# A change to a kernel

A Trainium2 kernel in Tile for eight cores. Each change is traced through the code before it is run; then its result is given, and at the end why.

## The inputs

From the reference program:

~~~python
D_MODEL = 1024
BATCH = 1
SEQ = 1024
DEPTH = 1
GRID_W = 64
WIN_R = 8
WIN_C = 16
NA_HEADS = 8
NA_HEAD_DIM = D_MODEL // 16
NA_WIDTH = NA_HEADS * NA_HEAD_DIM
GLA_HEADS = 4
GLA_DK = D_MODEL // 16
GLA_DV = D_MODEL // 8
GLA_KEY_WIDTH = GLA_HEADS * GLA_DK
GLA_VAL_WIDTH = GLA_HEADS * GLA_DV
GLA_RANK = 16
GLA_TAU = 16.0
HGRN_HEADS = 4
HGRN_DK = 128
HGRN_DV = D_MODEL // 8
HGRN_KEY_WIDTH = HGRN_HEADS * HGRN_DK
HGRN_VAL_WIDTH = HGRN_HEADS * HGRN_DV
CHUNK = 16
N_BRANCHES = 3
PROJ_SIZES = (NA_WIDTH, NA_WIDTH, NA_WIDTH,
              GLA_KEY_WIDTH, GLA_KEY_WIDTH, GLA_VAL_WIDTH, GLA_VAL_WIDTH, 2 * GLA_RANK,
              HGRN_KEY_WIDTH, 2 * HGRN_KEY_WIDTH, HGRN_VAL_WIDTH, HGRN_VAL_WIDTH,
              N_BRANCHES * D_MODEL)
PROJ_WIDTH = sum(PROJ_SIZES)
FFN_HIDDEN = ((8 * D_MODEL // 3 + 255) // 256) * 256
N_MOD = 6
RMS_EPS = 1e-6
NEG_INF = -1e30
F_FLOOR = 1e-30
kernel_name = 'hybrid_na_gla_hgrn2_encoder'
_drawn_inputs = setup_float32
def setup_float32(seed: int = 0) -> dict:
    key = jax.random.key(0)
    ks = jax.random.split(key, 24)
    nrm = lambda k, shape, scale: jax.random.normal(k, shape, jnp.float32) * scale
    return {
        'x': nrm(ks[0], (BATCH, SEQ, D_MODEL), 1.0),
        'c': nrm(ks[1], (BATCH, D_MODEL), 1.0),
        'w_ada': nrm(ks[2], (DEPTH, D_MODEL, N_MOD * D_MODEL), D_MODEL ** -0.5),
        'b_ada': nrm(ks[3], (DEPTH, N_MOD * D_MODEL), 0.02),
        'norm1_w': 1.0 + nrm(ks[4], (DEPTH, D_MODEL), 0.02),
        'w_in': nrm(ks[5], (DEPTH, D_MODEL, PROJ_WIDTH), D_MODEL ** -0.5),
        'na_rpb': nrm(ks[6], (DEPTH, NA_HEADS, 2 * WIN_R - 1, 2 * WIN_C - 1), 0.1),
        'gla_lr_up': nrm(ks[7], (DEPTH, 2, GLA_RANK, GLA_KEY_WIDTH), GLA_RANK ** -0.5),
        'gla_lr_bias': nrm(ks[8], (DEPTH, 2, GLA_KEY_WIDTH), 0.02),
        'gla_norm_w': 1.0 + nrm(ks[9], (DEPTH, GLA_DV), 0.02),
        'hgrn_lb_logits': nrm(ks[10], (DEPTH, 2 * HGRN_KEY_WIDTH), 1.0),
        'hgrn_norm_w': 1.0 + nrm(ks[11], (DEPTH, HGRN_DV), 0.02),
        'w_proj_na': nrm(ks[12], (DEPTH, NA_WIDTH, D_MODEL), NA_WIDTH ** -0.5),
        'w_proj_gla': nrm(ks[13], (DEPTH, GLA_VAL_WIDTH, D_MODEL), GLA_VAL_WIDTH ** -0.5),
        'w_proj_hgrn': nrm(ks[14], (DEPTH, HGRN_VAL_WIDTH, D_MODEL), HGRN_VAL_WIDTH ** -0.5),
        'w_out': nrm(ks[15], (DEPTH, D_MODEL, D_MODEL), D_MODEL ** -0.5),
        'norm2_w': 1.0 + nrm(ks[16], (DEPTH, D_MODEL), 0.02),
        'w_ffn_gate': nrm(ks[17], (DEPTH, D_MODEL, FFN_HIDDEN), D_MODEL ** -0.5),
        'w_ffn_up': nrm(ks[18], (DEPTH, D_MODEL, FFN_HIDDEN), D_MODEL ** -0.5),
        'w_ffn_down': nrm(ks[19], (DEPTH, FFN_HIDDEN, D_MODEL), FFN_HIDDEN ** -0.5),
        'final_norm_w': 1.0 + nrm(ks[20], (D_MODEL,), 0.02),
    }
def setup_float32(seed=0):
    import zlib
    import numpy as np
    out = dict(_drawn_inputs(seed))
    spreads = {}
    factors = {'norm1_w': 4.489,
     'na_rpb': 79.175,
     'gla_lr_bias': 22.076,
     'gla_norm_w': 25.45,
     'hgrn_norm_w': 26.31,
     'norm2_w': 17.354,
     'final_norm_w': 24.605}
    for name, (base, spread) in spreads.items():
        noise = np.random.default_rng([zlib.crc32(name.encode()), seed]).standard_normal(out[name].shape)
        drawn = base * np.exp(spread * noise) if base else spread * noise
        out[name] = __import__('jax').numpy.asarray(drawn.astype(out[name].dtype))
    for name, factor in factors.items():
        out[name] = (out[name] * factor).astype(out[name].dtype)
    return out
def setup_inputs():
    return {k: jnp.asarray(v).astype(jnp.bfloat16) for k, v in setup_float32(0).items()}
~~~

## The kernel

This version passes the check below. Parts that the changes do not touch are left out, as marked.

~~~python
import numpy as np
import ml_dtypes
import concourse.bass as bass
from concourse import libnrt, mybir
from concourse.kernels.custom_comms.mesh import (
    tile_mesh_allgather_device,
    tile_mesh_alltoall_device,
)
BF = mybir.dt.bfloat16
F32 = mybir.dt.float32
U8 = mybir.dt.uint8
AF = mybir.ActivationFunctionType
OP = mybir.AluOpType
AX = mybir.AxisListType
CORES = ("core_a", "core_b", "hbm")
ALL = [list(range(8))]
D = 1024
FH = 2816
def input_shard_spec():
    return {
        "na_rpb": (None, CORES, None, None),
    }
def _consts():
# ... lines 24 to 26 left out
    for d in range(2):
        cc = c if d == 0 else 63 - c
        cs = np.clip(cc - 8, 0, 48)
        for base, n, d0 in ((0, 896, -3), (896, 640, -2)):
            j = np.arange(n)
            delta, rk, kc = j // 128 + d0, (j % 128) // 64, j % 64
            kcc = kc if d == 0 else 63 - kc
            ok = (kcc[None] >= cs[:, None]) & (kcc[None] < cs[:, None] + 16)
            if base:
                diff = 2 * delta[None] + rk[None] - rq[:, None]
                lo, hi = (-4, 3) if d == 0 else (-3, 4)
                ok &= (diff >= lo) & (diff <= hi)
            dm[d, :, base : base + n] = np.where(ok, 3.0e38, -1e30)
# ... lines 40 to 44 left out
    lm = np.zeros((128, 6, 32), np.uint8)
    jj, ii = (p % 32)[:, None], np.arange(32)[None]
    lm[:, 0] = jj == ii
    for n in range(5):
# ... lines 49 to 52 left out
    b = ml_dtypes.bfloat16
    return (
        dm.astype(b),
        np.concatenate([eye, rev, f64], 1).astype(b),
        perm.astype(b),
        lm.reshape(128, 192),
        eye,
    )
def kernel(tc, ins, outs):
    nc = tc.nc
    V, S, G, T, SP = nc.vector, nc.scalar, nc.gpsimd, nc.tensor, nc.sync
    out = outs[0]
    dm, ij, perm, lm, eyef = _consts()
    dm_d = nc.inline_tensor(dm, name="c_dm")
    ij_d = nc.inline_tensor(ij, name="c_ij")
    perm_d = nc.inline_tensor(perm, name="c_perm")
    lm_d = nc.inline_tensor(lm, name="c_lm")
    eye_d = nc.inline_tensor(eyef, name="c_eye")
    mod_g = nc.dram_tensor("mod_g", [4096], F32)
    rp_d = nc.dram_tensor("rp_d", [640], BF)
    pid = nc.partition_id()
    rev = pid // 4
    h4 = pid % 4
    w_in = ins["w_in"][0]
    wv = w_in.rearrange("(k p) n -> p k n", p=128)
    from contextlib import ExitStack
    es = ExitStack()
    with es:
        cst = es.enter_context(tc.sbuf_pool(name="cst", bufs=1))
        pp = es.enter_context(tc.psum_pool(name="pp", bufs=1))
        def bank(dt=F32, n=512):
            return pp.tile([128, n], dt, tag="a", bufs=4, name="ps_a")
        def bank2():
            return pp.tile([128, 1024], F32, tag="s2", bufs=2, name="ps_s2")
        NB = 13
        wpool = es.enter_context(tc.sbuf_pool(name="wst", bufs=NB))
        cnt = {"alloc": 0, "rel": 0}
        def slot_tile():
            assert cnt["alloc"] - NB < cnt["rel"], "slot still in use"
            cnt["alloc"] += 1
            return wpool.tile([128, 4096], BF, tag="w", name="w")
        half = cst.tile([128, 16], F32, name="half")
        G.memset(half[:], -0.5)
        dmy = cst.tile([128, 1], F32, name="dmy")
        G.memset(dmy[:], 1.0)
        early = es.enter_context(ExitStack())
        ep = early.enter_context(tc.sbuf_pool(name="early", bufs=1, side="right"))
        wa = slot_tile()[:, 0:2048].rearrange("p (k n) -> p k n", k=8)
        xr = [slot_tile()[:].rearrange("p (t n) -> p t n", t=4) for _ in range(2)]
        xT = [slot_tile()[:].rearrange("p (k n) -> p k n", k=8) for _ in range(2)]
        wfA = slot_tile()[:].rearrange("p (k n) -> p k n", k=8)
        wfB = slot_tile()[:, 0 : 8 * 336].rearrange("p (k n) -> p k n", k=8)
        wa2 = slot_tile()[:].rearrange("p (k n) -> p k n", k=8)
        wav = ins["w_ada"][0].rearrange("(k p) n -> p k n", p=128)
        man = tc.manual_schedule()
        man.__enter__()
        c8 = ep.tile([8, 128], BF, name="c8")
        SP.dma_start(out=c8[:], in_=ins["c"][0].rearrange("(k p) -> k p", p=128))
        for i in range(2):
            (S if i else SP).dma_start(
                out=wa[:, 4 * i : 4 * i + 4, :], in_=wav[:, 4 * i : 4 * i + 4, bass.ds(pid * 256, 256)]
            )
        idj = cst.tile([128, 384], BF, name="idj")
        G.dma_start(out=idj[:], in_=ij_d[:, :])
        I, J, F64 = idj[:, 0:128], idj[:, 128:256], idj[:, 256:384]
        ba = ep.tile([1, 256], BF, name="ba")
        G.dma_start(out=ba[:], in_=ins["b_ada"][:, bass.ds(pid * 256, 256)])
        eyeF = cst.tile([128, 128], F32, name="eyeF")
        eye8 = eyeF[0:8, 0:8]
        G.dma_start(out=eyeF[:], in_=eye_d[:, :])
        pm = cst.tile([128, 128], BF, name="pm")
        G.dma_start(out=pm[:], in_=perm_d[bass.ds(rev, 1), :, :].rearrange("o p n -> p (o n)"))
        nst = cst.tile([16, 128], BF, name="nst")
        G.dma_start(out=nst[0:8, :], in_=ins["norm1_w"][0].rearrange("(k p) -> k p", p=128))
        G.dma_start(out=nst[8:16, :], in_=ins["norm2_w"][0].rearrange("(k p) -> k p", p=128))
        rp = ep.tile([1, 2, 640], BF, name="rp")
# ... lines 129 to 132 left out
        def load_x(t):
            row = rev * (7 - 2 * t) + t
            return SP.dma_start(out=xr[t // 4][:, t % 4, :], in_=x[bass.ds(row * 128, 128), :])
        for t in range(8):
            load_x(t)
        th = ep.tile([8, 128], F32, name="th")
        ca8 = ep.tile([8, 128], BF, name="ca8")
        S.activation(out=th[:], in_=c8[:], func=AF.Sigmoid)
        V.tensor_tensor(out=ca8[:], in0=th[:], in1=c8[:], op=OP.mult)
        psb = bank(BF, 1024)
        T.transpose(out=psb[:, 0:8], in_=ca8[:], identity=idj[0:8, 0:8])
        ca = cst.tile([128, 8], BF, name="ca")
        V.tensor_copy(out=ca[:], in_=psb[:, 0:8])
        ml = ep.tile([1, 256], F32, name="ml")
        ps0 = bank()
        for k in range(8):
            T.matmul(ps0[0:1, 0:256], lhsT=ca[:, k : k + 1], rhs=wa[:, k, :], start=k == 0, stop=k == 7)
        cnt["rel"] = 1
        gate = V.tensor_tensor(out=ml[:], in0=ps0[0:1, 0:256], in1=ba[:], op=OP.add)
        mrow = ep.tile([8, 256], F32, name="mrow")
        tile_mesh_allgather_device(tc, mrow[:], ml[:], "R p f -> S (R p) f", replica_groups=ALL)
        def after(inst, dep):
            tc.add_manual_dep(
                inst.ins, dep.ins.name,
                mybir.DependencyInfo(mybir.DependencyClass.Sync, mybir.DependencyReason.DATA),
                reason="bulk loads stay behind the modulation exchange",
            )
# ... lines 160 to 171 left out
        xo = cst.tile([128, D], BF, name="xo")
# ... lines 173 to 178 left out
        ssq = ep.tile([128, 16], F32, name="ssq")
        rst = ep.tile([128, 16], F32, name="rst")
        def rstd(dst, src, n, eps=1e-6):
            G.tensor_scalar(out=src, in0=src, scalar1=1.0 / n, scalar2=eps, op0=OP.mult, op1=OP.add)
            G.tensor_tensor(out=dst, in0=src, in1=half[:, 0 : src.shape[1]], op=OP.pow)
        junk = ep.tile([128, D], BF, name="junk")
        xoT = ep.tile([128, 8, 128], BF, name="xoT")
        junk2 = xoT[:].rearrange("p k n -> p (k n)")
        def sumsq(eng, src, col):
            if eng is S:
                S.activation(out=junk[:], in_=src, func=AF.Square, accum_out=ssq[:, col : col + 1])
            else:
                V.scalar_tensor_tensor(
                    out=junk2, in0=src, scalar=1.0, in1=src, op0=OP.mult, op1=OP.mult,
                    accum_out=ssq[:, col : col + 1],
                )
        xoT = ep.tile([128, 8, 128], BF, name="xoT")
        def dgm(col, pmat):
            dg = ep.tile([128, 128], BF, name="dg", bufs=4)
            V.tensor_scalar_mul(out=dg[:], in0=pmat, scalar1=rst[:, col : col + 1])
            return dg
        def tmm(src, dg):
            pss = []
            for g in range(2):
                ps = bank() if g else bank2()
                for kk in range(4):
                    k = g * 4 + kk
                    T.matmul(
                        ps[:, kk * 128 : kk * 128 + 128],
                        lhsT=src[:, k * 128 : k * 128 + 128], rhs=dg[:], start=True, stop=True,
                    )
                pss.append(ps)
            return pss
        def evac(pss, col, dst):
            for g in range(2):
                i = pss[g][:, 0:512].rearrange("p (k n) -> p k n", k=4)
                if g == 0 or col % 4 == 3:
                    S.copy(out=dst(g), in_=i)
                else:
                    V.tensor_copy(out=dst(g), in_=i)
        def xsrc(t):
            return xo[:] if t == 8 else xr[t // 4][:, t % 4, :]
        def stats(*grp):
            for t in grp:
                sumsq(S if t % 2 else V, xsrc(t), t)
            rstd(rst[:, grp[0] : grp[-1] + 1], ssq[:, grp[0] : grp[-1] + 1], D)
        def xdst(t):
            return lambda g: xT[t // 4][:, g * 4 : g * 4 + 4, (t % 4) * 128 : (t % 4) * 128 + 128]
        hT = xT
        def modulate(hf):
            for k in range(8):
                if k % 8 in (3, 6, 7):
                    S.activation(out=hT[hf][:, k, :], in_=xT[hf][:, k, :], func=AF.Identity,
                                 scale=A1[:, k : k + 1], bias=ab[:, k : k + 1])
                else:
                    V.tensor_scalar(out=hT[hf][:, k, :], in0=xT[hf][:, k, :], scalar1=A1[:, k : k + 1],
                                    scalar2=ab[:, k : k + 1], op0=OP.mult, op1=OP.add)
        rfl = rp[:, 0, 64:529]
        rfa = rfl.ap
# ... lines 238 to 253 left out
        lmk = cst.tile([128, 192], U8, name="lmk")
        G.dma_start(out=lmk[:], in_=lm_d[:, :])
        lru = cst.tile([16, 64], BF, name="lru")
# ... lines 257 to 262 left out
        lrb16 = cst.tile([128, 1], BF, name="lrb16")
# ... lines 264 to 271 left out
        nwb = cst.tile([128, 256], BF, name="nwb")
        G.dma_start(out=nwb[:, 0:128], in_=ins["gla_norm_w"][0:1, :].partition_broadcast(128))
        G.dma_start(out=nwb[:, 128:256], in_=ins["hgrn_norm_w"][0:1, :].partition_broadcast(128))
        ab = cst.tile([128, 48], F32, name="ab")
        nwc = cst.tile([128, 16], F32, name="nwc")
        A1 = cst.tile([128, 8], F32, name="A1")
        A2 = cst.tile([128, 8], F32, name="A2")
        psb = bank(BF, 1024)
        T.transpose(out=psb[:, 0:16], in_=nst[:], identity=idj[0:16, 0:16])
        V.tensor_copy(out=nwc[:], in_=psb[:, 0:16])
        ps = bank()
        for j in range(2):
            T.transpose(out=ps[:, j * 8 : j * 8 + 8], in_=mrow[:, j * 128 : j * 128 + 128], identity=eye8)
        V.tensor_copy(out=ab[:, 0:16].rearrange("p (r j) -> p j r", j=2),
                      in_=ps[:, 0:16].rearrange("p (j r) -> p j r", j=2))
        V.scalar_tensor_tensor(out=A1[:], in0=ab[:, 8:16], scalar=1.0, in1=nwc[:, 0:8], op0=OP.add, op1=OP.mult)
# ... lines 288 to 295 left out
        Gt = cst.tile([128, D], BF, name="Gt")
        braw = Gt[:, 0:896]
        msk = cst.tile([128, 1536], BF, name="msk")
# ... lines 299 to 311 left out
        hoT = cst.tile([128, 8, 128], BF, name="hoT")
        def own():
            evac(tmm(xo[:], d8), 8, lambda g: xoT[:, g * 4 : g * 4 + 4, :])
            for k in range(8):
                G.tensor_scalar(out=hoT[:, k, :], in0=xoT[:, k, :], scalar1=A1[:, k : k + 1],
                                scalar2=ab[:, k : k + 1], op0=OP.mult, op1=OP.add)
# ... lines 318 to 322 left out
        for c0 in [5664 + 512 * j for j in range(5)] + [2560, 5152, 8224]:
# ... lines 324 to 332 left out
        for j0 in range(0, 22, 4):
            nj = min(4, 22 - j0)
            specs.append((dv[:, j0 : j0 + nj, :], nj, D))
        wts = []
        def pump():
            while len(wts) < len(specs) and cnt["alloc"] - NB < cnt["rel"]:
                src, k, n = specs[len(wts)]
                t = slot_tile()[:, 0 : k * n].rearrange("p (k n) -> p k n", k=k)
                SP.dma_start(out=t, in_=src)
                wts.append(t)
        def release(n=1):
            cnt["rel"] += n
            pump()
        lin = es.enter_context(ExitStack())
        lp = lin.enter_context(tc.sbuf_pool(name="lin", bufs=1, reuse_waits="tile"))
        W = (1024, 512)
        qr = [lp.tile([128, W[b]], BF, name=f"qr{b}") for b in range(2)]
        qP = [lp.tile([128, W[b]], BF, name=f"qP{b}") for b in range(2)]
        kS = [lp.tile([128, W[b]], BF, name=f"kS{b}") for b in range(2)]
        Tl = [{1 << n: lp.tile([128, W[b] >> n], F32, name=f"T{b}_{n}") for n in range(8)} for b in range(2)]
        S32 = [lp.tile([128, 256], BF, name=f"S32{b}") for b in range(2)]
        PT = [lp.tile([128, 8, 128], BF, name=f"PT{b}") for b in range(2)]
        vt = lp.tile([128, 8, 336], BF, name="vt")
# ... lines 356 to 358 left out
        send = cst.tile([128, 8, 320], BF, name="send")
        qz = lp.tile([128, D], BF, name="qz")
        kq = lp.tile([128, D], BF, name="kq")
        G.memset(qz[0:64, :], 0.0)
        lrb = cst.tile([128, 1], F32, name="lrb")
        nwh = cst.tile([128, 256], F32, name="nwh")
        def proj(c0, hf):
            ps = bank()
            for k in range(8):
                T.matmul(ps[:], lhsT=wfA[:, k, c0 : c0 + 128], rhs=hT[hf][:, k, :], start=k == 0, stop=k == 7)
            return ps
        ml2 = cst.tile([1, 512], F32, name="ml2")
        ba2 = cst.tile([1, 512], BF, name="ba2")
        G.dma_start(out=ba2[:], in_=ins["b_ada"][:, bass.ds(2048 + pid * 512, 512)])
        mrow2 = cst.tile([8, 512], F32, name="mrow2")
        a = Tl[0][1]
        def hgrn_mm(hf):
            return proj(0, hf), proj(128, hf)
        def hgrn_post(hf, pss):
            sl = slice(hf * 512, hf * 512 + 512)
            ps = pss[0]
            sg = lp.tile([128, 512], F32, tag="sg", name="sg", bufs=2)
            S.activation(out=sg[:], in_=ps[:], func=AF.Sigmoid)
            V.tensor_scalar_max(out=a[:, sl], in0=sg[:], scalar1=1e-30)
            S.activation(out=kS[0][:, sl], in_=ps[:], func=AF.Sigmoid, scale=-1.0)
            ps = pss[1]
            sg = lp.tile([128, 512], F32, tag="sg", name="sg", bufs=2)
            S.activation(out=sg[:], in_=ps[:], func=AF.Sigmoid)
            V.tensor_tensor(out=qr[0][:, sl], in0=ps[:], in1=sg[:], op=OP.mult)
            V.tensor_tensor(out=qP[0][:, sl], in0=qr[0][:, sl], in1=a[:, sl], op=OP.mult)
        def vproj(c):
            ps = bank()
            for k in range(8):
                T.matmul(ps[:, 0:336], lhsT=hT[c // 4][:, k, (c % 4) * 128 : (c % 4) * 128 + 128],
                         rhs=wfB[:, k, :], start=k == 0, stop=k == 7)
            S.copy(out=vt[:, c, :], in_=ps[:, 0:336])
        def prt(br, c):
            return slice(0, 128) if br == 0 else slice(c // 4 * 64, c // 4 * 64 + 64)
        def qc(src, br, c):
            b0 = c * 128 if br == 0 else (c % 4) * 128
            return src[br][prt(br, c), b0 : b0 + 128]
        def kc(br, c):
            return qc(kS, br, c)
        def lbank(br, w):
            ps = bank2() if br else bank()
            off = lambda c: c // 4 * 512 + c % 4 * w if br else c * w
            if br:
                v = ps[:].rearrange("p (g x) -> p g x", g=2)[:, :, 0 : 4 * w].rearrange("p g (n i) -> p g n i", i=w)
            else:
                v = ps[:, 0 : 8 * w].rearrange("p (g n i) -> p g n i", g=2, i=w)
            return ps, off, v
        def small(level, src, br):
            ps, off, v = lbank(br, 32)
# ... lines 412 to 418 left out
            V.copy_predicated(
                out=S32[br][:].rearrange("p (g n i) -> p g n i", g=2, i=32),
                mask=lmk[:, level * 32 : level * 32 + 32].unsqueeze(1).unsqueeze(1).to_broadcast([128, 2, 4, 32]),
                data=v,
            )
        def update(h, br):
            nb = W[br] // (2 * h)
            tl = Tl[br][h]
            tv = tl[:].rearrange("p (n t) -> p n t", t=2)
            qv = qP[br][:].rearrange("p (n t h) -> p n t h", t=2, h=h)[:, :, 1, :]
            V.tensor_tensor(out=qv, in0=qv, in1=tv[:, :, 0:1].to_broadcast([128, nb, h]), op=OP.mult)
            kv = kS[br][:].rearrange("p (n t h) -> p n t h", t=2, h=h)[:, :, 0, :]
            V.tensor_tensor(out=kv, in0=kv, in1=tv[:, :, 1:2].to_broadcast([128, nb, h]), op=OP.mult)
        def decays(br):
            for n in range(7):
                tv = Tl[br][1 << n][:].rearrange("p (n t) -> p n t", t=2)
                G.tensor_tensor(out=Tl[br][2 << n][:], in0=tv[:, :, 0], in1=tv[:, :, 1], op=OP.mult)
        def lin_levels(br):
            small(0, qr, br)
            yield
            for n in range(5):
                small(n + 1, qP, br)
                update(1 << n, br)
                yield
            for b in range(4):
                G.tensor_copy(out=PT[br][32 * b : 32 * b + 32, :, 32 * b : 32 * b + 32],
                              in_=S32[br][32 * b : 32 * b + 32, :].rearrange("p (c i) -> p c i", c=8))
            ps, off, v = lbank(br, 32)
            for c in range(8):
                kk, qq = kc(br, c), qc(qP, br, c)
                o = off(c)
                for b in (0, 64):
                    T.matmul(ps[b : b + 32, o : o + 32], lhsT=kk[:, b : b + 32],
                             rhs=qq[:, b + 32 : b + 64], start=True, stop=True,
                             tile_position=(prt(br, c).start, b))
            update(32, br)
            for b in (0, 64):
                S.copy(out=PT[br][b : b + 32, :, b + 32 : b + 64].rearrange("p (g n) i -> p g n i", g=2),
                       in_=v[b : b + 32])
            yield
            ps, off, v = lbank(br, 64)
            for c in range(8):
                kk, qq = kc(br, c), qc(qP, br, c)
                T.matmul(ps[0:64, off(c) : off(c) + 64], lhsT=kk[:, 0:64], rhs=qq[:, 64:128],
                         start=True, stop=True, tile_position=(prt(br, c).start, 0))
            update(64, br)
            S.copy(out=PT[br][0:64, :, 64:128].rearrange("p (g n) i -> p g n i", g=2), in_=v[0:64])
            yield
        KT = [lp.tile([128, 8, 128 >> b], BF, name=f"KT{b}") for b in range(2)]
        Sb = [lp.tile([128, 8, 128], BF, name=f"Sb{b}") for b in range(2)]
        st = [[lp.tile([128, 128], F32, name=f"st{br}{i}") for i in range(4)] for br in range(2)]
        vs = [slice(192, 320), slice(64, 192)]
        so = [192, 64]
        def lin_out(br):
            w = 128 >> br
            def kt(c0, c1, eng):
                psb = bank(BF, 1024)
                for c in range(c0, c1):
                    p = prt(br, c)
                    T.transpose(out=psb[:, c * w : c * w + w], in_=kc(br, c), identity=idj[p, p])
                (eng.copy if eng is S else eng.tensor_copy)(
                    out=KT[br][:, c0:c1, :], in_=psb[:, c0 * w : c1 * w].rearrange("p (c i) -> p c i", i=w)
                )
            def outs(c):
                ps = bank()
                T.matmul(ps[:, 0:128], lhsT=PT[br][:, c, :], rhs=vt[:, c, vs[br]], start=True, stop=c == 0)
                if c:
                    T.matmul(ps[:, 0:128], lhsT=qc(qP, br, c), rhs=Sb[br][prt(br, c), c, :], start=False, stop=True,
                             tile_position=(prt(br, c).start, 0))
                slot = rev * (7 - 2 * c) + c
                S.copy(out=send[:, bass.ds(slot, 1), so[br] : so[br] + 128],
                       in_=ps[:, 0:128].unsqueeze(1))
            if br:
                kt(0, 4, V)
                kt(4, 7, S)
            else:
                kt(0, 7, S)
            yield
            prod = []
            for c0, c1 in ((0, 4), (4, 7)):
                ps = bank2() if br else bank()
                for c in range(c0, c1):
                    p = prt(br, c)
                    T.matmul(ps[p, (c - c0) * 128 : (c - c0 + 1) * 128], lhsT=KT[br][:, c, :],
                             rhs=vt[:, c, vs[br]], start=True, stop=True, tile_position=(0, p.start))
                prod.append(ps)
            outs(0)
            yield
            for c in range(7):
                p = prt(br, c)
                pd = prod[c // 4][p, (c % 4) * 128 : (c % 4) * 128 + 128]
                cur, nxt = st[br][c % 4], st[br][(c + 1) % 4]
                tcol = c if br == 0 else c % 4
                if c == 0:
                    V.tensor_copy(out=nxt[p, :], in_=pd)
                else:
                    V.scalar_tensor_tensor(out=nxt[p, :], in0=cur[p, :], scalar=Tl[br][128][p, tcol : tcol + 1],
                                           in1=pd, op0=OP.mult, op1=OP.add)
                if br == 1 and c == 3:
                    V.tensor_copy(out=nxt[64:128, :], in_=nxt[0:64, :])
                p = prt(br, c + 1)
                if br:
                    G.tensor_copy(out=Sb[br][p, c + 1, :], in_=nxt[p, :])
                else:
                    S.copy(out=Sb[br][p, c + 1, :], in_=nxt[p, :])
                if br:
                    outs(c + 1)
                yield
            if br == 0:
                for c in range(1, 8):
                    outs(c)
                    if c % 2:
                        yield
        lrT = lp.tile([16, D], BF, name="lrT")
        def gla_qk(hf):
            ps = proj(256, hf)
            o = slice(hf * 64, hf * 64 + 64)
            S.mul(out=qr[1][o, :], in_=ps[0:64, :], mul=0.125)
            S.copy(out=kS[1][o, :], in_=ps[64:128, :])
        def gla_decay():
            psb = bank(BF, 1024)
            for c in range(8):
                T.transpose(out=psb[0:16, c * 128 : c * 128 + 128], in_=vt[:, c, 320:336], identity=I)
            S.copy(out=lrT[:], in_=psb[0:16, :])
            yield
            zp = bank()
            for hf in range(2):
                T.matmul(zp[hf * 64 : hf * 64 + 64, :], lhsT=lru[:],
                         rhs=lrT[:, hf * 512 : hf * 512 + 512], start=True, stop=True)
            za = lp.tile([128, 512], F32, tag="sg", bufs=2, name="za")
            zb = lp.tile([128, 512], F32, tag="sg", bufs=2, name="zb")
            S.activation(out=za[:], in_=zp[:], func=AF.Abs, bias=lrb[:])
            V.tensor_scalar(out=zb[:], in0=zp[:], scalar1=lrb[:], scalar2=0.0, op0=OP.add, op1=OP.min)
            S.activation(out=za[:], in_=za[:], func=AF.Exp, scale=-1.0)
            S.activation(out=za[:], in_=za[:], func=AF.Ln, bias=1.0)
            G.tensor_tensor(out=zb[:], in0=zb[:], in1=za[:], op=OP.subtract)
            S.activation(out=Tl[1][1][:], in_=zb[:], func=AF.Exp, scale=1.0 / 16)
        def na_qk(hf):
            sl = slice(hf * 512, hf * 512 + 512)
            ps = proj(384, hf)
            S.mul(out=qz[64:128, sl], in_=ps[0:64, :], mul=0.125)
            S.copy(out=kq[:, sl], in_=ps[:])
        nm = lp.tile([128, 8], F32, name="nm")
        sm = lp.tile([128, 8], F32, name="sm")
        ri = lp.tile([128, 8], F32, name="ri")
        def na_win(t):
            if t < 2:
                return 0, 4, (3 - t) * 128
            if t > 5:
                return 4, 4, (7 - t) * 128
            return t - 2, 5, 896
        naP = {}
        def na_a(t):
            lo, nk, b0 = na_win(t)
            ps = bank2()
            for j0 in range(0, nk, 4):
                w = min(4, nk - j0) * 128
                o = j0 * 128
                T.matmul(ps[:, o : o + w], lhsT=F64, rhs=bia[:, b0 + o : b0 + o + w], start=True, stop=False)
                T.matmul(ps[:, o : o + w], lhsT=qz[:, t * 128 : t * 128 + 128],
                         rhs=kq[:, (lo + j0) * 128 : (lo + j0) * 128 + w], start=False, stop=True)
            w = nk * 128
            V.tensor_reduce(out=nm[:, t : t + 1], in_=ps[:, 0:w], axis=AX.X, op=OP.max, negate=True)
            P = lp.tile([128, 640], BF, name="P", bufs=3)
            S.activation(out=P[:, 0:w], in_=ps[:, 0:w], func=AF.Exp, bias=nm[:, t : t + 1],
                         accum_out=sm[:, t : t + 1])
            naP[t] = P
        def na_b(t):
            lo, nk, b0 = na_win(t)
            w = nk * 128
            P = naP[t]
            V.reciprocal(out=ri[:, t : t + 1], in_=sm[:, t : t + 1])
            psb = bank(BF, 1024)
            for j in range(nk):
                T.transpose(out=psb[:, j * 128 : j * 128 + 128], in_=P[:, j * 128 : j * 128 + 128], identity=I)
            Pt = lp.tile([128, 640], BF, name="Pt", bufs=2)
            if t % 2:
                S.copy(out=Pt[:, 0:w], in_=psb[:, 0:w])
            else:
                V.tensor_copy(out=Pt[:, 0:w], in_=psb[:, 0:w])
            naP[t] = Pt
        def na_c(t):
            lo, nk, b0 = na_win(t)
            Pt = naP[t]
            po = bank()
            for j in range(nk):
                T.matmul(po[:, 0:64], lhsT=Pt[:, j * 128 : j * 128 + 128], rhs=vt[:, lo + j, 0:64],
                         start=j == 0, stop=j == nk - 1)
            slot = rev * (7 - 2 * t) + t
            S.mul(out=send[:, bass.ds(slot, 1), 0:64], in_=po[:, 0:64].unsqueeze(1), mul=ri[:, t : t + 1])
        gt = cst.tile([128, 3072], BF, name="gt")
        def gates(i):
            w = wts[{5: 7, 6: 5, 7: 6}.get(i, i)]
            ps = bank()
            for k in range(8):
                T.matmul(ps[:], lhsT=hoT[:, k, :], rhs=w[:, k, :], start=k == 0, stop=k == 7)
            release()
            if i < 6:
                S.activation(out=gt[:, i * 512 : (i + 1) * 512], in_=ps[:], func=AF.Tanh, scale=0.5)
            else:
                i -= 6
                t1 = cst.tile([128, 512], F32, name="t1")
                S.activation(out=t1[:], in_=ps[:], func=AF.Tanh, scale=0.5)
                V.scalar_tensor_tensor(out=t1[:], in0=t1[:], scalar=1.0, in1=ps[:], op0=OP.add, op1=OP.mult)
                V.tensor_tensor(
                    out=Gt[:, i * 512 : i * 512 + 512].rearrange("p (h n) -> p h n", h=4),
                    in0=t1[:].rearrange("p (h n) -> p h n", h=4),
                    in1=nwh[:, i * 128 : i * 128 + 128].unsqueeze(1).to_broadcast([128, 4, 128]),
                    op=OP.mult,
                )
        h0 = hgrn_mm(0)
        p6, p7 = tmm(xsrc(6), d6), tmm(xsrc(7), d7)
        evac(p6, 6, xdst(6))
        evac(p7, 7, xdst(7))
        modulate(1)
        hgrn_post(0, h0)
        stats(8)
        cnt["rel"] = 3
        pump()
        vproj(0)
        vproj(1)
        h1 = hgrn_mm(1)
        d8 = dgm(8, I)
        hgrn_post(1, h1)
        decays(0)
        vproj(2)
        H = lin_levels(0)
        next(H)
        own()
        vproj(3)
        next(H)
        vproj(4)
        V.tensor_copy(out=lrb[:], in_=lrb16[:])
        vproj(5)
        next(H)
        vproj(6)
        vproj(7)
        next(H)
        gla_qk(0)
        GD = gla_decay()
        next(GD)
        V.tensor_tensor(out=bia[:, 896:1536], in0=braw[:, 128:768], in1=msk[:, 896:1536], op=OP.min)
        V.tensor_tensor(out=bia[:, 0:896], in0=braw, in1=msk[:, 0:896], op=OP.min)
        V.tensor_scalar_mul(out=nwh[:], in0=nwb[:], scalar1=0.5)
        next(H)
        gla_qk(1)
        next(GD, None)
        decays(1)
        next(H)
        na_qk(0)
        next(H)
        na_qk(1)
        next(H)
        na_a(0)
        ps0 = bank()
        for kk in range(8):
            T.matmul(ps0[0:1, :], lhsT=ca[:, kk : kk + 1], rhs=wa2[:, kk, :], start=kk == 0, stop=kk == 7)
        V.tensor_tensor(out=qP[1][:], in0=qr[1][:], in1=Tl[1][1][:], op=OP.mult)
        V.tensor_tensor(out=ml2[:], in0=ps0[0:1, :], in1=ba2[:], op=OP.add)
        tile_mesh_allgather_device(tc, mrow2[:], ml2[:], "R p f -> S (R p) f", replica_groups=ALL)
        G.dma_start(out=mod_g[:].rearrange("(r f) -> r f", r=8), in_=mrow2[:])
        release(5)
        na_a(1)
        na_b(0)
        GL = lin_levels(1)
        HO = lin_out(0)
        for k in range(8):
            next(GL)
            next(HO, None)
            if k < 6:
                na_a(k + 2)
            next(HO, None)
            if k < 7:
                na_b(k + 1)
            if 0 < k < 4:
                next(HO, None)
            na_c(k)
            if k in (2, 5, 6, 7):
                gates({2: 0, 5: 1, 6: 2, 7: 3}[k])
        GO = lin_out(1)
        next(GO)
        gates(4)
        for _ in GO:
            pass
        lin.close()
        early.close()
        wk = es.enter_context(tc.sbuf_pool(name="wk", bufs=1, reuse_waits="tile"))
        recv = wk.tile([128, 8, 320], BF, name="recv")
        tile_mesh_alltoall_device(tc, recv[:], send[:], replica_groups=ALL)
        rna = wk.tile([128, 8, 64], BF, name="rna")
        G.tensor_copy(out=rna[:], in_=recv[:, :, 0:64])
        g2b = wk.tile([128, D], F32, name="g2b")
        fnw = wk.tile([128, D], BF, name="fnw")
        gates(6)
        hx = wk.tile([128, 8, 129], BF, name="hx")
        g1a = wk.tile([128, 8], F32, name="g1a")
        ps = bank()
        for j in range(4):
            T.transpose(out=ps[:, j * 8 : j * 8 + 8], in_=mrow2[:, j * 128 : j * 128 + 128], identity=eye8)
        V.tensor_copy(out=ab[:, 16:48].rearrange("p (r j) -> p j r", j=4),
                      in_=ps[:, 0:32].rearrange("p (j r) -> p j r", j=4))
        V.scalar_tensor_tensor(out=A2[:], in0=ab[:, 32:40], scalar=1.0, in1=nwc[:, 8:16], op0=OP.add, op1=OP.mult)
        V.tensor_tensor(out=g1a[:], in0=A2[:], in1=ab[:, 16:24], op=OP.mult)
        V.tensor_copy(out=hx[:, :, 128:129], in_=ab[:, 24:32].unsqueeze(2))
        yT = wk.tile([128, 3, 4, 128], BF, name="yT")
        pscs = []
        for br, o in ((0, 64), (1, 192)):
            ps = bank2()
            T.matmul(ps[:, 0:512], lhsT=I, rhs=recv[:, 0:4, o : o + 128], start=True, stop=False)
            T.matmul(ps[:, 0:512], lhsT=J, rhs=recv[:, 4:8, o : o + 128], start=False, stop=True)
            pscs.append(ps)
        psn = bank()
        for f in range(4):
            T.matmul(psn[:, f * 128 : f * 128 + 128], lhsT=rna[:, 2 * f : 2 * f + 2, :].rearrange("p a b -> p (a b)"),
                     rhs=I if f < 2 else J, start=True, stop=True)
        pxo = bank(BF, 1024)
        for k in range(8):
            T.transpose(out=pxo[:, k * 128 : k * 128 + 128], in_=xo[:, k * 128 : k * 128 + 128], identity=I)
        gates(7)
        ss = wk.tile([128, 8], F32, name="ss")
        rs = wk.tile([128, 8], F32, name="rs")
        y = wk.tile([128, D], BF, name="y")
        for br in range(2):
            sq = wk.tile([128, 512], F32, name="sq", bufs=2)
            S.activation(out=sq[:], in_=pscs[br][:, 0:512], func=AF.Square)
            V.tensor_reduce(out=ss[:, br * 4 : br * 4 + 4], in_=sq[:].rearrange("p (h n) -> p h n", h=4),
                            axis=AX.X, op=OP.add)
            rstd(rs[:, br * 4 : br * 4 + 4], ss[:, br * 4 : br * 4 + 4], 128)
        S.copy(out=yT[:, 0, :, :], in_=psn[:].rearrange("p (k n) -> p k n", k=4))
        xoT2 = wk.tile([128, 8, 128], BF, name="xoT2")
        S.copy(out=xoT2[:], in_=pxo[:].rearrange("p (k n) -> p k n", k=8))
        xoA = wk.tile([128, 8, 128], F32, name="xoA", tag="bigA")
# ... lines 751 to 756 left out
        )
        gates(5)
        S.activation(out=dmy[:], in_=half[:, 0:1], func=AF.Silu)
        wp, wo = wts[8:11], wts[11:13]
        mb = {}
        def wproj(b, n):
            sl = slice(n * 512, n * 512 + 512)
            ps = bank()
            for k in range(4):
                T.matmul(ps[:], lhsT=yT[:, b, k, :], rhs=wp[b][:, k, sl], start=k == 0, stop=k == 3)
            return ps
        def gated(b, n, ps):
            m = wk.tile([128, 512], BF, name=f"m{b}{n}")
            V.scalar_tensor_tensor(out=m[:], in0=gt[:, b * 1024 + n * 512 : b * 1024 + n * 512 + 512],
                                   scalar=1.0, in1=ps[:], op0=OP.add, op1=OP.mult)
            mb[b, n] = m
        def ynorm(br):
            for h in range(4):
                f = br * 512 + h * 128
                V.scalar_tensor_tensor(out=y[:, f : f + 128], in0=pscs[br][:, h * 128 : h * 128 + 128],
                                       scalar=rs[:, br * 4 + h : br * 4 + h + 1], in1=Gt[:, f : f + 128],
                                       op0=OP.mult, op1=OP.mult)
            psb = bank(BF, 1024)
            for h in range(4):
                T.transpose(out=psb[:, h * 128 : h * 128 + 128],
                            in_=y[:, br * 512 + h * 128 : br * 512 + h * 128 + 128], identity=I)
            S.copy(out=yT[:, 1 + br, :, :], in_=psb[:, 0:512].rearrange("p (k n) -> p k n", k=4))
# ... lines 784 to 788 left out
        for b in (1, 2):
            for n in range(2):
                gated(b, n, wproj(b, n))
        release(3)
        mT = wk.tile([128, 8, 128], BF, name="mT")
        for n in range(2):
            ps = bank()
            for kk in range(4):
                for b in range(3):
# ... lines 798 to 800 left out
        x1T = wk.tile([128, 8, 128], F32, name="x1T", tag="bigB")
        sqT = wk.tile([128, 8, 128], BF, name="sqT")
        dT = wk.tile([128, 8, 128], BF, name="dT")
        onec = wk.tile([128, 1], BF, name="onec")
        G.memset(onec[:], 1.0)
        for hf in range(2):
            for c4 in range(4):
                cb = hf * 4 + c4
                p = (bank() if cb % 3 else bank2())[:, 0:128]
                for k in range(8):
                    T.matmul(p, lhsT=wo[k // 4][:, k % 4, cb * 128 : cb * 128 + 128], rhs=mT[:, k, :],
                             start=k == 0, stop=k == 7)
                V.scalar_tensor_tensor(out=hx[:, cb, 0:128], in0=p, scalar=g1a[:, cb : cb + 1],
                                       in1=xoA[:, cb, :], op0=OP.mult, op1=OP.add)
                V.scalar_tensor_tensor(out=x1T[:, cb, :], in0=p, scalar=ab[:, 16 + cb : 17 + cb],
                                       in1=xoT2[:, cb, :], op0=OP.mult, op1=OP.add)
                S.activation(out=sqT[:, cb, :], in_=x1T[:, cb, :], func=AF.Square)
            hs = slice(hf * 4, hf * 4 + 4)
            G.tensor_tensor(out=dT[:, hs, :], in0=x1T[:, hs, :], in1=xoT2[:, hs, :], op=OP.subtract)
        release(2)
        s2 = wk.tile([128, 8], F32, name="s2")
        rbc = wk.tile([128, 128], F32, name="rbc")
        x1 = wk.tile([128, D], F32, name="x1")
        fT = wk.tile([128, 22, 128], BF, name="fT")
        pS = bank2()
        def v3(ps, n):
            return ps[:, 0 : n * 129].rearrange("p (j n) -> p j n", j=n)
        wi = 13
        for j0 in range(0, 22, 4):
            nj = min(4, 22 - j0)
            n3 = min(nj, 3)
            pc = bank2() if nj == 4 else None
            pss, bs = [], wk.tile([128, 8], F32, name="bs", bufs=2)
            for u in range(2):
                w = wts[wi]
                wi += 1
                ps = bank()
                pss.append(ps)
                for j in range(nj):
                    o = pc[:, u * 129 : u * 129 + 129] if j == 3 else ps[:, j * 129 : j * 129 + 129]
                    for k in range(8):
                        T.matmul(o, lhsT=w[:, k, j * 128 : j * 128 + 128], rhs=hx[:, k, :],
                                 start=k == 0, stop=k == 7)
                    if j0 == 0 and u == 1 and j == 2:
                        T.matmul(pS[:, 128:256], lhsT=s2[:, 1:2].to_broadcast([128, 128]), rhs=eyeF[:],
                                 start=True, stop=True)
                        V.tensor_copy(out=rbc[:], in_=pS[:, 128:256])
                release()
                if j0 == 0 and u == 0:
                    for k in range(8):
                        T.matmul(pS[:, 0:1], lhsT=sqT[:, k, :], rhs=onec[:], start=k == 0, stop=k == 7)
                    V.tensor_scalar(out=s2[:, 0:1], in0=pS[:, 0:1], scalar1=1.0 / D, scalar2=1e-6,
                                    op0=OP.mult, op1=OP.add)
                    G.tensor_tensor(out=s2[:, 1:2], in0=s2[:, 0:1], in1=half[:, 0:1], op=OP.pow)
            if j0 == 4:
                psd = bank(BF, 1024)
                for k in range(8):
                    T.transpose(out=psd[:, k * 128 : k * 128 + 128], in_=dT[:, k, :], identity=I)
            ts = [wk.tile([128, 4, 128], F32, name=f"t{u}", bufs=2) for u in range(2)]
            sgl = wk.tile([128, 4, 128], BF, name="sgl", bufs=2)
            rb = rbc[:].unsqueeze(1)
            for u in range(2):
                v = v3(pss[u], n3)
# ... lines 864 to 880 left out
        def down(j, n, lo, hi):
            T.matmul(pd[n, lo][:, 0 : hi - lo], lhsT=fT[:, j, :], rhs=wd[j // 4][:, j % 4, n * 512 + lo : n * 512 + hi],
                     start=j == 0, stop=j == 21)
        x2 = wk.tile([128, D], F32, name="x2", tag="bigA")
        z = wk.tile([128, D], F32, name="z", tag="bigB")
        jk = wk.tile([128, 512], BF, name="jk")
        def resid(n, lo, hi, col, ze):
            sl = slice(n * 512 + lo, n * 512 + hi)
            V.tensor_tensor(out=x2[:, sl], in0=pd[n, lo][:, 0 : hi - lo], in1=g2b[:, sl], op=OP.mult)
            V.tensor_tensor(out=x2[:, sl], in0=x2[:, sl], in1=x1[:, sl], op=OP.add)
            S.activation(out=jk[:, 0 : hi - lo], in_=x2[:, sl], func=AF.Square, scale=1.0 / 32,
                         accum_out=s2[:, col : col + 1])
            ze.tensor_tensor(out=z[:, sl], in0=x2[:, sl], in1=fnw[:, sl], op=OP.mult)
# ... lines 894 to 899 left out
        V.scalar_tensor_tensor(out=s2[:, 5:6], in0=s2[:, 2:3], scalar=1e-6, in1=s2[:, 3:4], op0=OP.add, op1=OP.add)
# ... lines 901 to 903 left out
        V.tensor_tensor(out=s2[:, 6:7], in0=s2[:, 4:5], in1=s2[:, 5:6], op=OP.add)
        G.tensor_tensor(out=s2[:, 7:8], in0=s2[:, 6:7], in1=half[:, 0:1], op=OP.pow)
        of = wk.tile([128, D], BF, name="of")
        S.mul(out=of[:, 0:384], in_=z[:, 0:384], mul=s2[:, 7:8])
        V.tensor_scalar_mul(out=of[:, 384:D], in0=z[:, 384:D], scalar1=s2[:, 7:8])
# ... lines 909 to 942 left out
~~~

## The check

Each version is built for the chip and then run in the instruction-level simulator with its race detector on. The run must end, and the outputs must be finite and agree with the reference within bounds. A version can fail by a data race, a semaphore race, a deadlock, NaN or inf, wrong values, a read of memory that it has not written, or a refusal by the build. The simulator fills memory that was never written with NaN and refuses most reads of bytes that still belong to an earlier tile. Tile gives a tile its slot at its first write; tiles of one tag take their slots in the order in which the code first writes them, while other ready work may be reordered; a deadlock over slots is found when the kernel is built.

## Change 1, to the kernel above

~~~diff
--- before.py
+++ after.py
@@ -80,8 +80,11 @@
     with es:
         cst = es.enter_context(tc.sbuf_pool(name="cst", bufs=1))
         pp = es.enter_context(tc.psum_pool(name="pp", bufs=1))
-        def bank(dt=F32, n=512):
-            return pp.tile([128, n], dt, tag="a", bufs=4, name="ps_a")
+        ring = {"i": 0, "n": 4}
+        def bank(dt=F32, n=512, i=None):
+            if i is None:
+                i = ring["i"] = (ring["i"] + 1) % ring["n"]
+            return pp.tile([128, n], dt, tag=f"a{i}", bufs=1, name="ps_a")
         def bank2():
             return pp.tile([128, 1024], F32, tag="s2", bufs=2, name="ps_s2")
         NB = 13
@@ -494,17 +497,20 @@
             else:
                 kt(0, 7, S)
             yield
-            prod = []
-            for c0, c1 in ((0, 4), (4, 7)):
-                ps = bank2() if br else bank()
+            def products(c0, c1):
+                ps = bank2() if br else bank(i=3)
                 for c in range(c0, c1):
                     p = prt(br, c)
                     T.matmul(ps[p, (c - c0) * 128 : (c - c0 + 1) * 128], lhsT=KT[br][:, c, :],
                              rhs=vt[:, c, vs[br]], start=True, stop=True, tile_position=(0, p.start))
-                prod.append(ps)
+                return ps
+            prod = [products(0, 4), products(4, 7) if br else None]
             outs(0)
             yield
             for c in range(7):
+                if c == 4 and not br:
+                    prod[1] = products(4, 7)
+                    yield
                 p = prt(br, c)
                 pd = prod[c // 4][p, (c % 4) * 128 : (c % 4) * 128 + 128]
                 cur, nxt = st[br][c % 4], st[br][(c + 1) % 4]
@@ -607,25 +613,32 @@
             slot = rev * (7 - 2 * t) + t
             S.mul(out=send[:, bass.ds(slot, 1), 0:64], in_=po[:, 0:64].unsqueeze(1), mul=ri[:, t : t + 1])
         gt = cst.tile([128, 3072], BF, name="gt")
+        def gate_steps(ids, b=None):
+            for i in ids:
+                w = wts[{5: 7, 6: 5, 7: 6}.get(i, i)]
+                ps = bank(i=b)
+                for k in range(8):
+                    T.matmul(ps[:], lhsT=hoT[:, k, :], rhs=w[:, k, :], start=k == 0, stop=k == 7)
+                    if k < 7:
+                        yield
+                release()
+                if i < 6:
+                    S.activation(out=gt[:, i * 512 : (i + 1) * 512], in_=ps[:], func=AF.Tanh, scale=0.5)
+                else:
+                    i -= 6
+                    t1 = cst.tile([128, 512], F32, name="t1")
+                    S.activation(out=t1[:], in_=ps[:], func=AF.Tanh, scale=0.5)
+                    V.scalar_tensor_tensor(out=t1[:], in0=t1[:], scalar=1.0, in1=ps[:], op0=OP.add, op1=OP.mult)
+                    V.tensor_tensor(
+                        out=Gt[:, i * 512 : i * 512 + 512].rearrange("p (h n) -> p h n", h=4),
+                        in0=t1[:].rearrange("p (h n) -> p h n", h=4),
+                        in1=nwh[:, i * 128 : i * 128 + 128].unsqueeze(1).to_broadcast([128, 4, 128]),
+                        op=OP.mult,
+                    )
+                yield
         def gates(i):
-            w = wts[{5: 7, 6: 5, 7: 6}.get(i, i)]
-            ps = bank()
-            for k in range(8):
-                T.matmul(ps[:], lhsT=hoT[:, k, :], rhs=w[:, k, :], start=k == 0, stop=k == 7)
-            release()
-            if i < 6:
-                S.activation(out=gt[:, i * 512 : (i + 1) * 512], in_=ps[:], func=AF.Tanh, scale=0.5)
-            else:
-                i -= 6
-                t1 = cst.tile([128, 512], F32, name="t1")
-                S.activation(out=t1[:], in_=ps[:], func=AF.Tanh, scale=0.5)
-                V.scalar_tensor_tensor(out=t1[:], in0=t1[:], scalar=1.0, in1=ps[:], op0=OP.add, op1=OP.mult)
-                V.tensor_tensor(
-                    out=Gt[:, i * 512 : i * 512 + 512].rearrange("p (h n) -> p h n", h=4),
-                    in0=t1[:].rearrange("p (h n) -> p h n", h=4),
-                    in1=nwh[:, i * 128 : i * 128 + 128].unsqueeze(1).to_broadcast([128, 4, 128]),
-                    op=OP.mult,
-                )
+            for _ in gate_steps([i]):
+                pass
         h0 = hgrn_mm(0)
         p6, p7 = tmm(xsrc(6), d6), tmm(xsrc(7), d7)
         evac(p6, 6, xdst(6))
@@ -682,24 +695,35 @@
         na_b(0)
         GL = lin_levels(1)
         HO = lin_out(0)
+        ring["n"] = 3
+        GQ = gate_steps(range(5), 3)
+        def fill(n):
+            for _ in range(n):
+                next(GQ, None)
         for k in range(8):
             next(GL)
             next(HO, None)
             if k < 6:
                 na_a(k + 2)
+            fill(1 if k > 4 else 0)
             next(HO, None)
             if k < 7:
                 na_b(k + 1)
             if 0 < k < 4:
                 next(HO, None)
+            fill(1 if k > 4 else 0)
             na_c(k)
-            if k in (2, 5, 6, 7):
-                gates({2: 0, 5: 1, 6: 2, 7: 3}[k])
+            fill(3 if k > 4 else 0)
         GO = lin_out(1)
+        fill(2)
         next(GO)
-        gates(4)
+        fill(3)
+        next(GO)
+        fill(1)
         for _ in GO:
-            pass
+            fill(1)
+        fill(40)
+        ring["n"] = 4
         lin.close()
         early.close()
         wk = es.enter_context(tc.sbuf_pool(name="wk", bufs=1, reuse_waits="tile"))
~~~

### Trace

1. The hunks in order.
   - `bank`: tag `"a"` with `bufs=4` becomes four tags `a0`..`a3` with `bufs=1`. A counter `ring` picks one in turn, or `i` fixes it.
   - `lin_out`: the two product tiles of branch 0 move to `a3`, the second is made at `c == 4` with an added `yield`; branch 1 keeps `bank2`.
   - `gates` becomes the generator `gate_steps`, with a `yield` between matmuls; `gates(i)` drains it.
   - Main loop: `ring["n"] = 3`, `GQ = gate_steps(range(5), 3)` on `a3`, `fill` calls, then `ring["n"] = 4`. It touches `wts[0..4]`, `gt[:, 0:2560]` and `release`.

2. PSUM space. Each `a` tile is 512 F32 or 1024 BF, so 2 KiB, one bank. Four tags give 8 KiB, and `s2` gives 2 × 4 KiB = 8 KiB. The total is 16 KiB, exactly the 16 KiB per partition of PSUM that the Trainium skill's PSUM page gives. The old sum was also 4 × 2 + 8, so no byte is added. Each tag sits in its own bank.

3. The rule has tightened: four slots shared by one tag become a fixed rotation. Question: is any tile still read after its own tag comes round again? With `manual_schedule` the code order is the order to test, and a tile is safe if it is finished before the fourth following ring call (n = 4) or the third (n = 3). Otherwise the new first write would wait for a read issued behind it.

4. n = 4, before the main loop.
   - `h0 = hgrn_mm(0)` takes two banks, say r and r+1. `tmm` for 6 and 7 take r+2 and r+3 (`ps = bank() if g else bank2()`).
   - The next ring call is `vproj(0)`, which takes r again. `evac(p6...)`, `evac(p7...)` and `hgrn_post(0, h0)` all stand before it, so the readers of r come first. This is the tightest place, and it fits with nothing to spare.
   - The `tmm` calls of lines 238-253 and 288-295 are left out. Each holds one `bank2` as well, and `s2` has two buffers; `evac` reads both halves in one call. So at most two ring tiles from `tmm` are open there, within four.
   - `h1` takes two, and `hgrn_post(1, h1)` comes before `vproj(2)`.
   - `proj`, `vproj`, `gla_qk`, `na_qk`, `lbank(0, ...)`, `psb`/`zp` in `gla_decay` and `ps0` are each written and read inside one step. These close.

5. n = 3 phase: which ring tiles are open across another? `na_b` copies `psb` to `Pt`, `na_c` scales `po`, `outs` copies `ps`, and `kt` copies `psb`, each before returning. `lin_levels(1)` uses `bank2` only. The counter may stand at 3 on entry; `(3 + 1) % 3` is 1, so `a3` is never taken by the ring in this phase.

6. `a3` is shared by HO's products and GQ. Resumes of HO, numbered:
   - 1: `kt`. 2: `products(0, 4)` and `outs(0)`. 3-6: c = 0..3. 7: `products(4, 7)`. 8-10: c = 4..6. 11-14: `outs(1)`; `outs(2)`, `outs(3)`; `outs(4)`, `outs(5)`; `outs(6)`, `outs(7)`. 15: end.
   - Calls: k = 0 makes 1-2, k = 1 makes 3-5, k = 2 makes 6-8, k = 3 makes 9-11, k = 4 makes 12-13, k = 5 makes 14-15.
   - `prod[0]` is last read in resume 6 (c = 3, `pd = prod[c // 4]`), and the new product tile is written in resume 7, after it. `prod[1]` is last read in resume 10, at k = 3.
   - GQ first writes `a3` at k = 5, by `fill(1 if k > 4 else 0)`. The two users never overlap in code order.

7. Question: does `prod[1]` get read while it is `None`? For `br == 0`, c = 4 enters `if c == 4 and not br` first, and c // 4 becomes 1 only from c = 4. For `br == 1` both are made at once: two `bank2` tiles, both `s2` buffers. GL has had its eight `next` calls by then, and `fill` never calls `bank2`, so `s2` is free through GO's c = 6.

8. GQ step count. Each gate has seven yields after k = 0..6 and one at the end, so 8 resumes; five gates need 40. Given: k = 5, 6, 7 give 5 each, 15. Then 2 makes 17, 3 makes 20, 1 makes 21. GO has 9 yields, two taken by `next(GO)`, leaving 7 fills, 28. `fill(40)` covers the last 12. All five gates are complete before `ring["n"] = 4` and before `lin.close()`, so `gt[:, 0:2560]` is fully written before `gated`.

9. Accumulation across yields. Gate i opens `a3` with `start=k == 0` and then adds seven times, with other matmuls between. The Trainium skill's PSUM page says that `first_mm` clears only the bank holding its output. The interleaved matmuls go to `a0`..`a2` and `s2`, so the partial sum in `a3` survives. A new gate cannot enter early: `S.activation(out=gt...)` is issued in the same resume as k = 7, before the last `yield`. The next gate's start matmul is therefore ordered behind a read already issued.

10. Weight slots. Before the loop 8 tiles are allocated; `cnt["rel"] = 3` allows 16, so `wts[0..7]` exist, and `release(5)` allows 21, so `wts[0..12]`. GQ reads `wts[0]` to `wts[4]`, in order.
    - The first GQ release makes `rel` 9 and pumps allocation index 21, which reuses the slot of index 8, `wts[0]`. Its eight matmuls are already issued. The last makes it 13, with 18 weights, the same as before at `lin.close()`.
    - `gates(6)`, `gates(7)` and `gates(5)` then use `wts[5]`, `wts[6]` and `wts[7]`. SP refills wait only for work issued earlier, so they close no cycle with PE.

11. Data of the moved gates. `hoT` is written by `own()`, long before. The gates move later, not earlier, and `hoT` lives in `cst`. Operands are as before: PE to PSUM, then ScalarE to SBUF. GpSimd receives no PSUM operand.

12. n = 4 again after the loop. `gates(6)`, `ps`, `psn`, `pxo` and `gates(7)` take five consecutive banks; `psn` is followed by `pxo` and `gates(7)` only, then `S.copy(out=yT[:, 0, ...])` reads it. `pxo` is read directly after. `gates(5)` comes later.
    - In the FFN loop `pss` takes two per pass, and `psd` one at `j0 == 4`. From `psd` the fourth following ring call is the second of `j0 = 12`. The readers of `psd` and the allocation of `pd` lie in left-out lines; the printed lines give no longer hold than this.

13. Weighing. No bank is shared by two open tiles in the printed code, no read precedes its write, and no generator is left unfinished. The riskiest new access is GQ's write to `a3` after HO's products. It is closed by resume 10 at k = 3 against `fill(1 if k > 4 else 0)`. The remaining doubt is a long-held ring tile in left-out lines. The forecast is that the version passes.

Verdict before the run: it passes the check (chance of passing: 88 in 100).

### Result

The version passed the check.

## Why change 1 passed

A near version deadlocked:

~~~text
concourse.bass_interp.DeadlockException: Deadlock detected!
Tile ps_a_1055 (needed by I-1056, InstMatmult from kernel.py::596) is waiting for a slot of tag 'a0' of pool 'pp' (bufs=1); all of that tag's slots are held by ps_a_1042.
Tile w_1199 (needed by I-1200, InstDMACopy from kernel.py::344) is waiting for a slot of tag 'w' (without tag= or offset=, a tile's tag is its name) of pool 'wst' (bufs=13); all of that tag's slots are held by w_463, w_465, w_467, w_469, w_471, w_473, w_475, w_477, w_965, w_967, w_969, w_971, w_973.
If the tiles on a line above must be live at the same time, raise bufs= for their tag or give some of them another tag.
[cut]
~~~

From that version to this one:

~~~diff
--- before.py
+++ after.py
@@ -498,15 +498,18 @@
                 kt(0, 7, S)
             yield
-            prod = []
-            for c0, c1 in ((0, 4), (4, 7)):
-                ps = bank2() if br else bank()
+            def products(c0, c1):
+                ps = bank2() if br else bank(i=3)
                 for c in range(c0, c1):
                     p = prt(br, c)
                     T.matmul(ps[p, (c - c0) * 128 : (c - c0 + 1) * 128], lhsT=KT[br][:, c, :],
                              rhs=vt[:, c, vs[br]], start=True, stop=True, tile_position=(0, p.start))
-                prod.append(ps)
+                return ps
+            prod = [products(0, 4), products(4, 7) if br else None]
             outs(0)
             yield
             for c in range(7):
+                if c == 4 and not br:
+                    prod[1] = products(4, 7)
+                    yield
                 p = prt(br, c)
                 pd = prod[c // 4][p, (c % 4) * 128 : (c % 4) * 128 + 128]
@@ -703,5 +706,5 @@
             if k < 6:
                 na_a(k + 2)
-            fill(1)
+            fill(1 if k > 4 else 0)
             next(HO, None)
             if k < 7:
@@ -709,7 +712,7 @@
             if 0 < k < 4:
                 next(HO, None)
-            fill(1)
+            fill(1 if k > 4 else 0)
             na_c(k)
-            fill(1 if k < 6 else 2)
+            fill(3 if k > 4 else 0)
         GO = lin_out(1)
         fill(2)
~~~

The change gives each of the four banks of tag `"a"` its own tag with `bufs=1`, taken in a fixed turn. A tile kept open across later `bank()` calls now blocks its own turn. With the single tag `"a"` and `bufs=4`, the two product tiles of branch 0 held two slots and the other two served every other `bank()` call.

The near version drew both products from the ring with `ps = bank2() if br else bank()`. With the ring at three, at `k == 0` the order is `kt`, the first product tile, the second, `outs(0)`, then `psb` in `na_b(1)`. That fifth call returns to the bank of the first product, whose reads at c = 0 to 3 stand later in the code.

The message says this: `ps_a_1055` waits for tag `a0`, held by `ps_a_1042`. By the hunk headers, line 596 of that version is the `T.transpose` of `na_b`. The ids from 1042 to 1055 fit the first product tile and its four matmuls, the second tile and its three, the tile, matmul and copy of `outs(0)`, the reciprocal, and then `psb`. The pair is therefore `psb` and the first product. The `w_1199` line is likely fallout: 8 + 5 slots are full, and the reader that frees one is behind the stall.

Here `bank(i=3)` takes the products off the ring. The second is made at `c == 4`, after the last read of the first, and `fill(1 if k > 4 else 0)` keeps GQ off `a3` until k = 5, when resume 10, at k = 3, has read the second.

The rule comes from the tool: a tag's slot goes in code order.

On a chip. No chip run of this version is shown, and a pass in the simulator leaves that open.

The trace in hindsight. The forecast was right. Step 6 decided it, with step 3 giving the rule: the resumes of HO recount as stated, `prod[0]` is last read in resume 6, `prod[1]` in resume 10 at k = 3, and GQ's first write falls at k = 5. The doubts left in step 4 (tiles made in left-out lines before the main loop) and in step 12 (the FFN lines, `psd` and `pd`) rested on lines not printed; the pass settles both for the simulator. Step 8's 40 resumes and step 10's 13 weights also recount, the latter against the 13 slot holders in the message.

To carry over. When one tag with several slots is split into one-slot tags taken in rotation, count for every tile how many later allocations come before its last read, above all for tiles kept open across generator yields.
